# A change to a kernel

A Trainium2 kernel in raw Bass. Each change is traced through the code before it is run; then its result is given, and at the end why.

## The inputs

From the reference program:

~~~python
D_MODEL = 1024
BATCH = 1
SEQ = 256
DEPTH = 1
N_MEM = 256
N_HEADS_A = 8
HEAD_DIM_A = 64
WIDTH_A = N_HEADS_A * HEAD_DIM_A
DILATED_PATTERNS = ((128, 1), (512, 4), (2048, 16))
N_HEADS_B = 8
QK_NOPE_DIM = 64
QK_ROPE_DIM = 32
V_DIM_B = 64
WIDTH_B = N_HEADS_B * V_DIM_B
Q_LORA_RANK = 256
KV_LORA_RANK = 128
ROPE_THETA = 10000.0
MIX_WIDTH = WIDTH_A + WIDTH_B
IN_PROJ_WIDTH = 3 * WIDTH_A + Q_LORA_RANK + KV_LORA_RANK + QK_ROPE_DIM
NUM_BUCKETS = 32
MAX_DISTANCE = 1024
N_HEADS_MEM = 4
HEAD_DIM_MEM = D_MODEL // N_HEADS_MEM
N_EXPERTS = 32
TOP_K = 4
D_EXPERT = D_MODEL
SWIGLU_LIMIT = 7.0
SWIGLU_ALPHA = 1.702
EXPERT_BLOCK = 256
Q_BLOCK = 128
EPS = 1e-6
NEG_INF = -1e30
kernel_name = "hybrid_dilated_mla_moe_encoder"
_drawn_inputs = setup_inputs
def setup_inputs(seed: int = 0) -> dict:
    key = jax.random.key(seed)
    ks = jax.random.split(key, 32)
    f32 = jnp.float32
    L = DEPTH
    def nrm(k, shape, scale):
        return jax.random.normal(k, shape, f32) * scale
    def gain(k, shape):
        return 1.0 + 0.05 * jax.random.normal(k, shape, f32)
    x = nrm(ks[0], (BATCH, SEQ, D_MODEL), 1.0)
    mem = nrm(ks[1], (BATCH, N_MEM, D_MODEL), 1.0)
    positions = (jnp.arange(SEQ, dtype=jnp.int32)[None, :]
                 + jax.random.randint(ks[2], (BATCH, 1), 0, 1024, dtype=jnp.int32))
    return {
        "x": x,
        "mem": mem,
        "positions": positions,
        "g_mix": gain(ks[3], (L, D_MODEL)),
        "w_in": nrm(ks[4], (L, D_MODEL, IN_PROJ_WIDTH), D_MODEL ** -0.5),
        "g_q_a": gain(ks[5], (L, Q_LORA_RANK)),
        "w_q_b": nrm(ks[6], (L, Q_LORA_RANK, N_HEADS_B * (QK_NOPE_DIM + QK_ROPE_DIM)), Q_LORA_RANK ** -0.5),
        "g_kv_a": gain(ks[7], (L, KV_LORA_RANK)),
        "w_kv_b": nrm(ks[8], (L, KV_LORA_RANK, N_HEADS_B * (QK_NOPE_DIM + V_DIM_B)), KV_LORA_RANK ** -0.5),
        "rel_bias": nrm(ks[9], (NUM_BUCKETS, N_HEADS_A), 0.5),
        "g_out_a": gain(ks[10], (L, WIDTH_A)),
        "g_out_b": gain(ks[11], (L, WIDTH_B)),
        "w_o": nrm(ks[12], (L, MIX_WIDTH, D_MODEL), MIX_WIDTH ** -0.5),
        "g_xattn": gain(ks[13], (L, D_MODEL)),
        "g_mem": gain(ks[14], (L, D_MODEL)),
        "w_mq": nrm(ks[15], (L, D_MODEL, D_MODEL), D_MODEL ** -0.5),
        "w_mkv": nrm(ks[16], (L, D_MODEL, 2 * D_MODEL), D_MODEL ** -0.5),
        "w_mo": nrm(ks[17], (L, D_MODEL, D_MODEL), D_MODEL ** -0.5),
        "g_moe": gain(ks[18], (L, D_MODEL)),
        "w_router": nrm(ks[19], (L, D_MODEL, N_EXPERTS), D_MODEL ** -0.5),
        "b_router": nrm(ks[20], (L, N_EXPERTS), 0.01),
        "w_gate_up": nrm(ks[21], (L, N_EXPERTS, D_MODEL, 2 * D_EXPERT), D_MODEL ** -0.5),
        "b_gate_up": nrm(ks[22], (L, N_EXPERTS, 2 * D_EXPERT), 0.02),
        "w_down": nrm(ks[23], (L, N_EXPERTS, D_EXPERT, D_MODEL), D_EXPERT ** -0.5),
        "b_down": nrm(ks[24], (L, N_EXPERTS, D_MODEL), 0.02),
        "g_final": gain(ks[25], (D_MODEL,)),
    }
def setup_inputs(seed=0):
    import zlib
    import numpy as np
    out = dict(_drawn_inputs(seed))
    spreads = {}
    factors = {'g_xattn': 3.959, 'g_mem': 2.746, 'b_gate_up': 6.829, 'b_down': 7.861, 'b_router': 3.597}
    for name, (base, spread) in spreads.items():
        noise = np.random.default_rng([zlib.crc32(name.encode()), seed]).standard_normal(out[name].shape)
        drawn = base * np.exp(spread * noise) if base else spread * noise
        out[name] = __import__('jax').numpy.asarray(drawn.astype(out[name].dtype))
    for name, factor in factors.items():
        out[name] = (out[name] * factor).astype(out[name].dtype)
    return out
~~~

## The kernel

This version passes the check below. Parts that the changes do not touch are left out, as marked.

~~~python
import concourse.bass as bass
from concourse import mybir
from contextlib import ExitStack
import numpy as np
P = 128
D = 1024
SEQ = 256
TT = SEQ // P
KC = D // P
HEADS, DH = 8, 64
WA = HEADS * DH
QL, KVL = 256, 128
ROPE, NOPE = 32, 64
DQB = NOPE + ROPE
ZW = 3 * WA + QL + KVL + ROPE
ZN = ZW // 4
MH, MDH = 4, 256
NB = 32
NE, TOPK = 32, 4
BLK = 64
NOVF = SEQ * TOPK // BLK
NARROW, SMALL = NE - 1, 32
# ... lines 23 to 38 left out
LIMIT, ALPHA = 7.0, 1.702
# ... lines 40 to 44 left out
C_ID = 0
# ... lines 46 to 53 left out
G_MIX, G_X, G_MEM, G_MOE, G_OUT, G_QA, G_KVA = 0, 8, 16, 24, 32, 40, 42
# ... lines 55 to 73 left out
def encoder_kernel(nc, x, xT, mem, memT, pos, pos_col, posk, consts, log_counts, w_in, w_q_b, w_kv_b, rel_cur, rel_prev, w_o,
# ... lines 75 to 82 left out
    with ctx:
        def sb(name, cols, dt=f32):
            return ctx.enter_context(nc.sbuf_tensor(name, [P, cols], dt))
# ... lines 86 to 127 left out
        ident = cst[:, C_ID:C_ID + P]
        def win(k, lo=0, n=ZW):
# ... lines 130 to 157 left out
        xgT = gate_s = col_area(0, 512)
        hT = sig_s = col_area(512, 512)
# ... lines 160 to 166 left out
        up_s = h_s = extra_area(0, 512)
# ... lines 168 to 176 left out
        pick = spl(turn_area(1323, TT * BLK), TT)
        bsel = turn_area(1451, BLK // 2).bitcast(bf16)
# ... lines 179 to 192 left out
        quad = ctx.enter_context(nc.psum_tensor("quad", [P, 2048], f32))
        bank = [quad[:, 512 * i:512 * (i + 1)] for i in range(4)]
# ... lines 195 to 197 left out
        names = """
# ... lines 199 to 208 left out
            xg_copied xgT_mm mask_ready rank_mm gate_in gate_e gates_ready gtT_mm gtT_ready counts_ready
            chunks_used parts_used gathered xg_ready scattered hid_mm hid_ready out_copied gsel_mm gsel_ready
            pick_ready bsel_ready gtok_ready gate_ready sig_ready up_ready gu_ready hmid_ready bgu_ready
            y_done f_sq f_scaled fin_pool fin_act fin_ready
        """.split()
        S = {n: ctx.enter_context(nc.semaphore(n)) for n in names}
# ... lines 215 to 269 left out
        block = ctx.enter_context(nc.Block())
        @block.sync
# ... lines 272 to 393 left out
        @block.scalar
        def _(act):
# ... lines 396 to 421 left out
            def mem_columns(k):
# ... lines 423 to 426 left out
                act.activation(nT[:, k, :], memT_flat[:, k * SEQ:(k + 1) * SEQ], ACT.Copy,
                               scale=gain[:, G_MEM + k:G_MEM + k + 1]).then_inc(S["mT_ready"], 1)
# ... lines 429 to 432 left out
            for i in range(0, 8, 2):
                act.wait_ge(S["z_mm"], i + 1)
                act.activation(z[:, i // 4, (i % 4) * ZN:(i % 4 + 1) * ZN], bank[i][:, 0:ZN], ACT.Copy,
                               scale=stats_of["x"][3][:, i // 4:i // 4 + 1]).then_inc(S["z_act"], 1)
# ... lines 437 to 450 left out
            def mem_values_out(j, b):
                act.wait_ge(S["v_mm"], j + 1)
                t, n = divmod(j, 2)
                act.activation(v_mem[:, t, n * 512:(n + 1) * 512], bank[b][:, :], ACT.Copy,
                               scale=stats_of["mem"][3][:, t:t + 1]).then_inc(S["v_ready"], 1)
# ... lines 456 to 458 left out
            for j in range(4):
                act.wait_ge(S["qb_mm"], j + 1)
                t, n = divmod(j, 2)
                act.activation(qb[:, t, n * 384:(n + 1) * 384], bank[j][:, 0:384], ACT.Copy,
                               scale=stats_of["z"][3][:, t:t + 1]).then_inc(S["qb_ready"], 1)
            for j in range(2):
                act.wait_ge(S["aT_mm"], j + 1)
                act.activation(qT_a[:, 2 * j:2 * j + 2, :], spl(bank[j][:, :], 2), ACT.Copy,
                               scale=-DH ** -0.5).then_inc(S["qTa_ready"], 1)
# ... lines 468 to 472 left out
            for j in range(4):
                act.wait_ge(S["q96_mm"], j + 1)
                act.activation(qT96[0:DQB, 2 * j:2 * j + 2, :], spl(bank[j][0:DQB, :], 2), ACT.Copy,
                               scale=DQB ** -0.5).then_inc(S["q96_ready"], 1)
# ... lines 477 to 479 left out
            def exponentials(c):
# ... lines 481 to 483 left out
                for g in range(2):
                    for t in range(TT):
                        u = 4 * c + 2 * g + t
                        src = score[c % NSET][:, g, t, :] if c < 4 else score_banks[:, c % 2, g, t, :]
                        ins = act.activation(score[c % NSET][:, g, t, :], src, ACT.Exp, bias=nmax[:, u:u + 1],
                                             scale=-1.0 if c < 4 else 1.0, accum_out=den[:, u:u + 1])
# ... lines 490 to 495 left out
            def pair_out(c):
                act.wait_ge(S["pv_mm"], c + 1)
                o = bank[PV_BANKS[c]][:, 0:SEQ]
                act.activation(oT[:, c, :], o, ACT.Copy, scale=gain[:, G_OUT + c:G_OUT + c + 1]).then_inc(S["oT_ready"], 1)
# ... lines 500 to 520 left out
            for j in range(4):
                act.wait_ge(S["qm_mm"], j + 1)
                act.activation(qT_m[:, 2 * j:2 * j + 2, :], spl(bank[4 + j][:, :], 2), ACT.Copy,
                               scale=MDH ** -0.5).then_inc(S["qm_ready"], 1)
            def mem_transposed(v):
                act.wait_ge(S["pmT_mm"], v + 1)
                if v >= 2:
                    act.wait_ge(S["om_mm"], v - 1)
                act.activation(probT_m[:, v % 2, :, :], spl(bank[2 + v % 2][:, :], 2), ACT.Copy).then_inc(S["pmT_ready"], 1)
            def mem_out(v):
                act.wait_ge(S["om_mm"], v + 1)
                act.activation(oT_m[:, 2 * v:2 * v + 2, :], spl(bank[4 + v % 2][:, :], 2), ACT.Copy).then_inc(S["om_ready"], 1)
            act.wait_ge(S["rs_ready"], SCALES["h"])
            for u in range(MH * TT):
                act.wait_ge(S["mmax_ready"], u + 1)
                if u >= NL:
                    act.wait_ge(S["pmT_mm"], (u - NL) // TT + 1)
                act.activation(prob_m[:, u % NL, :], bank[(0, 1, 6, 7)[u % 4]][:, 0:SEQ], ACT.Exp, bias=nm8[:, u:u + 1],
                               scale=stats_of["h"][3][:, u % TT:u % TT + 1],
                               accum_out=dn8[:, u:u + 1]).then_inc(S["em_ready"], 1)
                if u % TT == 1 and u >= 3:
                    mem_transposed(u // TT - 1)
                if u == 7:
                    mem_out(0)
            mem_transposed(MH - 1)
            for v in range(1, MH):
                mem_out(v)
            fetch_table(2, ACT.Sqrt)
            def piece_squared(j):
                t, lo, n = PIECES[j]
                act.wait_ge(S["h2_ready"], j + 1)
                act.activation(bank[PIECE_BANKS[j]][:, 0:n], h[:, t, lo:lo + n], ACT.Square, scale=D ** -0.5,
                               accum_out=piece_sum[j]).then_inc(S["h2_sq"], 1)
            def token_root(t):
                act.wait_ge(S["ms_ready"], MEANS["h2"] + t)
                act.activation(stats_of["h2"][2][:, t:t + 1], stats_of["h2"][1][:, t:t + 1], ACT.Sqrt).then_inc(S["root_ready"], 1)
            for j in range(3):
                piece_squared(j)
            token_root(0)
            for j in range(3, 5):
                piece_squared(j)
            token_root(1)
            def gathered_copy(w):
                act.wait_ge(S["gathered"], w + 2)
                act.activation(xg_s, bank[2][:, :], ACT.Copy).then_inc(S["xg_copied"], 1)
            for t in range(TT):
                act.wait_ge(S["gate_in"], t + 1)
                act.activation(eg[:, t, :], top[:, t, 0:TOPK], ACT.Exp, bias=nmax0[:, t:t + 1],
                               accum_out=esum[:, t:t + 1])
                act.activation(ex[:, t, :], lg[:, t, :], ACT.Exp, bias=nmax0[:, t:t + 1]).then_inc(S["gate_e"], 1)
            for i in range(2):
                act.wait_ge(S["gathered"], i + 1)
                act.activation(xg_s[:, 256 * i:256 * (i + 1)], bank[2 + i][:, 0:256], ACT.Copy).then_inc(S["xg_copied"], 1)
            act.wait_ge(S["gtT_mm"], 1)
            act.activation(gT, bank[4][0:NE, 0:SEQ], ACT.Copy).then_inc(S["gtT_ready"], 1)
            act.wait_ge(S["gtT_ready"], 1)
            act.wait_ge(S["xg_ready"], 2)
            act.wait_ge(S["gsel_ready"], 1)
            for t in range(TT):
                for n in range(2):
                    ins = act.activation(bank[4 + 2 * t + n][:, :], h[:, t, n * 512:(n + 1) * 512], ACT.Copy)
            ins.then_inc(S["out_copied"], 1)
            act.wait_ge(S["counts_ready"], 2)
            items = act.value_load(items_i[0:1, :], min_val=NE, max_val=NITEM - 1)
# ... lines 585 to 595 stand in the diff
                act.activation(gsel, bank[2][:, 0:TT * P], ACT.Copy).then_inc(S["gsel_ready"], 1)
                act.wait_ge(S["chunks_used"], w * NCH + NCH)
                for i in range(2):
                    act.activation(o_s[:, 256 * i:256 * (i + 1)], bank[3][:, 256 * i:256 * (i + 1)],
                                   ACT.Copy).then_inc(S["out_copied"], 1)
# ... lines 601 to 611 stand in the diff
            act.activation(spare[:, 0:512], bank[4][:, :], ACT.Square, scale=D ** -0.5,
                           accum_out=ss[:, 0:1]).then_inc(S["f_sq"], 1)
            act.wait_ge(S["y_done"], 2)
            act.activation(col_area(0, D), y_banks[:, D:2 * D], ACT.Square, scale=D ** -0.5,
                           accum_out=ss[:, 2:3]).then_inc(S["f_sq"], 1)
            root("f", 2)
            for n, gained in ((0, "f_scaled"), (1, "fin_pool")):
                act.wait_ge(S[gained], 2 - n)
                if n == 0:
                    act.wait_ge(S["rs_ready"], SCALES["f"])
                act.activation(h[:, 0, n * 512:(n + 1) * 512], h[:, 0, n * 512:(n + 1) * 512], ACT.Copy,
                               scale=rs[:, 0:1]).then_inc(S["fin_act"], 1)
        @block.gpsimd
        def _(pool):
            pool.wait_ge(S["mem_row_out"], 1)
            for j in range(4):
                pool.wait_ge(S["kT_ready"], j + 1)
                pool.tensor_tensor(kT_mem[:, 2 * j:2 * j + 2, :], kT_mem[:, 2 * j:2 * j + 2, :],
                                   over(mem_row.unsqueeze(1), [P, 2, SEQ]), ALU.mult).then_inc(S["kT_scaled"], 1)
                if j == 2:
                    pool.wait_ge(S["bias_ev"], 8)
                    add_counts(pool, 0, 0)
            pool.wait_ge(S["bias_ev"], 16)
            add_counts(pool, 0, 1)
            pool.wait_ge(S["bias_ev"], 24)
            add_counts(pool, 1, 0)
            for c in range(NPAIR):
                if c % 4:
                    pool.wait_ge(S["osq_ready"], c + 1)
                    if c % 4 > 1:
                        pool.wait_ge(S["oss_pool"], sums_through(c - 1))
                    pool.tensor_tensor(square_sum[:, c // 4, :], square_sum[:, c // 4, :], square_s[:, c % 2, :],
                                       ALU.add).then_inc(S["oss_pool"], 1)
            pool.wait_ge(S["wm_mm"], 5)
            pool.memset(o_s, 0.0)
            pool.memset(gsel, 0.0).then_inc(S["gsel_ready"], 1)
            pool.wait_ge(S["ld_wr"], 32)
            pool.wait_ge(S["f_scaled"], 1)
            pool.tensor_tensor(h[:, 0, 512:D], h[:, 0, 512:D], g_row[:, 512:D], ALU.mult).then_inc(S["fin_pool"], 1)
        @block.vector
        def _(dve):
            links = [0]
            def link(ins):
                links[0] += 1
                ins.then_inc(S["vec_chain"], 1)
                dve.wait_ge(S["vec_chain"], links[0])
            def mean_square(of, n, width):
                ss, ms = stats_of[of][0][:, 0:n], stats_of[of][1][:, 0:n]
                dve.tensor_scalar(ms, ss, 1.0 / width, EPS, ALU.mult, ALU.add).then_inc(S["ms_ready"], 1)
            def refine(of, n):
                ms, y0, rs = (a[:, 0:n] for a in stats_of[of][1:4])
                nw = nwt[:, 0:n]
                dve.wait_ge(S["root_ready"], MEANS[of])
                link(dve.reciprocal(y0, y0))
                link(dve.tensor_tensor(nw, ms, y0, ALU.mult))
                link(dve.scalar_tensor_tensor(nw, nw, -0.5, y0, ALU.mult, ALU.mult))
                if of in SCALES:
                    dve.scalar_tensor_tensor(rs, nw, 1.5, y0, ALU.add, ALU.mult).then_inc(S["rs_ready"], 1)
                    dve.wait_ge(S["rs_ready"], SCALES[of])
                else:
                    link(dve.scalar_tensor_tensor(rs, nw, 1.5, y0, ALU.add, ALU.mult))
                return rs
# ... lines 674 to 703 left out
            link(dve.tensor_scalar(cnt_t, ang, float(1 / (2 * np.pi)), magic, ALU.mult, ALU.add))
            link(dve.tensor_scalar(cnt_t, cnt_t, -magic, None, ALU.add))
# ... lines 706 to 708 left out
            for c in (c1, c2, c3):
                link(dve.scalar_tensor_tensor(ang, cnt_t, -c, ang, ALU.mult, ALU.add))
# ... lines 711 to 713 left out
            dve.tensor_scalar(red, red, -1.0, float(np.pi / 2), ALU.mult, ALU.add).then_inc(S["trig_in"], 1)
# ... lines 715 to 742 left out
            dve.tensor_scalar(ms[:, 0:2], ss[:, 0:2], 1.0 / QL, EPS, ALU.mult, ALU.add)
            dve.tensor_scalar(ms[:, 2:4], ss[:, 2:4], 1.0 / KVL, EPS, ALU.mult, ALU.add).then_inc(S["ms_ready"], 1)
# ... lines 745 to 757 left out
            def rotary_key(t):
# ... lines 759 to 762 left out
                link(dve.tensor_tensor(kd[:, :, NOPE + half:DQB], over(tm[2], full), over(tm[3], full), ALU.add))
            def rotary_query(t):
# ... lines 765 to 767 left out
                dve.tensor_tensor(b, tm[2], tm[3], ALU.add).then_inc(S["rope_ready"], 1)
# ... lines 769 to 785 left out
            def bias_out(f):
# ... lines 787 to 789 left out
                dve.tensor_reduce(bias[:, t, :, k0:k0 + 16].rearrange("p h k -> p k h"),
                                  bank[f % 4][:, 0:384].rearrange("p (k h s) -> p k h s", k=16, s=3), X,
                                  ALU.add).then_inc(S["bias_ev"], 1)
# ... lines 793 to 798 left out
            def score_minima(c):
# ... lines 800 to 804 left out
                for g in range(2):
                    for t in range(TT):
                        u = 4 * c + 2 * g + t
                        ins = dve.tensor_tensor_reduce(score[c % NSET][:, g, t, :], score_banks[:, c % 2, g, t, :],
                                                       bias[:, t, 2 * c + g, :], 1.0, 3.0e38, ALU.add, ALU.min,
# ... lines 810 to 836 left out
            dve.tensor_scalar(stats_of["o"][1], bank[7][:, 0:4], 1.0 / WA, EPS, ALU.mult, ALU.add).then_inc(S["ms_ready"], 1)
# ... lines 838 to 844 left out
            for i, j in enumerate(WO_ORDER):
# ... lines 846 to 855 left out
                dve.scalar_tensor_tensor(hs, bank[WO_BANKS[j]][:, :], rs[:, 2 * t + g:2 * t + g + 1], hs,
                                         ALU.mult, ALU.add).then_inc(S["h_ready"], 1)
# ... lines 858 to 881 left out
            def residual(j):
# ... lines 883 to 885 left out
                dve.tensor_tensor(hs, bank[PIECE_BANKS[j]][:, 0:n], hs, ALU.add).then_inc(S["h2_ready"], 1)
# ... lines 887 to 892 left out
            def partial_mean(j, i):
                ss = piece_sum
                dve.wait_ge(S["h2_sq"], 4)
                link(dve.scalar_tensor_tensor(ss[i], ss[j], EPS, ss[i], ALU.add, ALU.add))
            def token_rs(t):
# ... lines 898 to 900 left out
                if t == 0:
                    dve.scalar_tensor_tensor(ms[:, 0:1], piece_sum[0], EPS, piece_sum[2], ALU.add,
                                             ALU.add).then_inc(S["ms_ready"], 1)
                else:
                    dve.tensor_tensor(ms[:, 1:2], piece_sum[3], piece_sum[4], ALU.add).then_inc(S["ms_ready"], 1)
# ... lines 906 to 908 left out
                link(dve.tensor_scalar(nw, nw, -0.5, 1.5, ALU.mult, ALU.add))
                dve.tensor_tensor(rs[:, t:t + 1], nw, y0[:, t:t + 1], ALU.mult).then_inc(S["rs_ready"], 1)
                dve.wait_ge(S["rs_ready"], SCALES["h2"] + t)
            def top_experts(t):
                dve.wait_ge(S["rt_mm"], t + 1)
                link(dve.scalar_tensor_tensor(lg[:, t, :], bank[t][:, 0:NE], stats_of["h2"][3][:, t:t + 1], brow, ALU.mult,
                                              ALU.add))
# ... lines 916 to 921 left out
                dve.tensor_scalar(nmax0[:, t:t + 1], top[:, t, 0:1], -1.0, None, ALU.mult).then_inc(S["gate_in"], 1)
                link(dve.tensor_scalar(unset[:, t, :], mask_bf[:, t, :], BIG, -BIG, ALU.mult, ALU.add))
            def places(t):
                dve.wait_ge(S["rank_mm"], t + 1)
                link(dve.tensor_tensor(place_e[:, t, :], bank[(7, 4)[t]][:, 0:NE], unset[:, t, :], ALU.add))
            def choose(e, off, tiles=range(TT)):
                for t in tiles:
                    dve.tensor_scalar(pick[:, t, :], cst[:, bass.ds(off + C_IOTA, BLK)], place_e[:, t, bass.ds(e, 1)],
                                      stats_of["h2"][3][:, t:t + 1], ALU.is_equal, ALU.mult).then_inc(S["pick_ready"], 1)
            def choose_bias(e):
                dve.tensor_copy(bsel[0:96, :], over(cst[0:96, bass.ds(e + C_MOD, 1)], [96, BLK])).then_inc(S["bsel_ready"], 1)
            def columns_out(src, c, n):
                halves = gain[:, G_MOE:G_MOE + KC].rearrange("p (n c) -> p c n", n=2)[:, c:c + n, :]
                cols = [a[:, c * P:(c + n) * P].rearrange("p (c n s) -> p c n s", c=n, n=2) for a in (xgT, src)]
                dve.tensor_tensor(cols[0], cols[1], over(halves.unsqueeze(3), [P, n, 2, BLK]), ALU.mult).then_inc(S["xg_ready"], 1)
# ... lines 937 to 959 left out
            cnt = bank[4][:, NE:2 * NE]
            link(dve.tensor_scalar(extra, cnt, float(BLK), None, ALU.is_gt))
            for m in range(2, SEQ // BLK):
                link(dve.scalar_tensor_tensor(extra, cnt, float(m * BLK), extra, ALU.is_gt, ALU.add))
            dve.tensor_copy(last_cnt, cnt[:, NARROW:NE])
            dve.tensor_copy(last0_i, extra[:, 0:1])
            dve.tensor_scalar(first_i, extra[:, 0:1], 1.0, None, ALU.add).then_inc(S["counts_ready"], 1)
            dve.wait_ge(S["gate_e"], 2)
            link(dve.reciprocal(ersum, esum))
            for t in range(TT):
                dve.scalar_tensor_tensor(gates_e[:, t, :], ex[:, t, :], ersum[:, t:t + 1], mask_bf[:, t, :], ALU.mult,
                                         ALU.mult).then_inc(S["gates_ready"], 1)
            dve.wait_ge(S["xgT_mm"], 1)
            columns_out(bank[2][:, 256:512], 0, 2)
            dve.wait_ge(S["xgT_mm"], 2)
            columns_out(bank[3], 2, 2)
            own = extra[:, NARROW:NE]
            link(dve.tensor_scalar(own, last_cnt, 1.0 / SMALL, -0.5 - 0.5 / SMALL, ALU.mult, ALU.add))
            link(dve.tensor_scalar(own, own, magic, None, ALU.add))
            link(dve.tensor_scalar(own, own, -magic, 0.0, ALU.add, ALU.max))
            link(dve.tensor_reduce(total_f, extra, X, ALU.add))
            dve.tensor_scalar(items_i, total_f, float(NE), None, ALU.add).then_inc(S["counts_ready"], 1)
            link(dve.tensor_scalar(cum, extra, 1.0, None, ALU.add))
            a, b = cum, cum2
            for s in (1, 2, 4, 8, 16):
                dve.tensor_copy(b[:, 0:s], a[:, 0:s])
                link(dve.tensor_tensor(b[:, s:NE], a[:, s:NE], a[:, 0:NE - s], ALU.add))
                a, b = b, a
            ends = a
            dve.tensor_copy(end_i, ends)
            dve.tensor_scalar(last_i, ends, -1.0, None, ALU.add).then_inc(S["ends_ready"], 1)
            item = cst[:, C_ITEM:C_ITEM + NITEM]
            def item_table(lo, n):
                full, it, part = [P, n, NE], item[:, lo:lo + n], ge_ends[:, 0:n, :]
                eid, beg = eid_f[:, lo:lo + n], beg_f[:, lo:lo + n]
                link(dve.tensor_tensor(part, over(it.unsqueeze(2), full), over(ends.unsqueeze(1), full), ALU.is_ge))
                link(dve.tensor_reduce(eid, part, X, ALU.add))
                link(dve.tensor_tensor(part, part, over(ends.unsqueeze(1), full), ALU.mult))
                link(dve.tensor_reduce(beg, part, X, ALU.max))
                dve.tensor_scalar(eid_i[:, lo:lo + n], eid, float(NE - 1), None, ALU.min)
                link(dve.tensor_tensor(beg, it, beg, ALU.subtract))
                rows = rows_f[:, 0:n]
                link(dve.tensor_scalar(rows, eid, float(NARROW), 1.0, ALU.is_lt, ALU.add))
                link(dve.scalar_tensor_tensor(off_i[:, lo:lo + n], beg, float(SMALL), rows, ALU.mult, ALU.mult))
            def place_gates(w, block):
                copies = P // block
                e_now = dve.value_load(eid_i[0:1, bass.ds(w, 1)], min_val=0, max_val=NE - 1)
                off_now = dve.value_load(off_i[0:1, bass.ds(w, 1)], min_val=0, max_val=SEQ - block)
                for t in range(TT):
                    ins = dve.tensor_scalar(gtok[:, t, :].rearrange("p (n s) -> p n s", n=copies),
                                            over(cst[:, bass.ds(off_now + C_IOTA, block)].unsqueeze(1), [P, copies, block]),
                                            place_e[:, t, bass.ds(e_now, 1)], gates_e[:, t, bass.ds(e_now, 1)], ALU.is_equal,
                                            ALU.mult)
                ins.then_inc(S["gtok_ready"], 1)
            def choose_next(w):
                nxt = w + 1
                e_nxt = dve.value_load(eid_i[0:1, bass.ds(nxt, 1)], min_val=0, max_val=NE - 1)
                off_nxt = dve.value_load(off_i[0:1, bass.ds(nxt, 1)], min_val=0, max_val=SEQ - SMALL)
                dve.wait_ge(S["gathered"], w + 2)
                choose(e_nxt, off_nxt)
                dve.wait_ge(S["chunks_used"], w * NCH + 1)
                choose_bias(e_nxt)
# ... lines 1022 to 1037 stand in the diff
                gathered_out(w + 1)
                place_gates(w, block)
            item_table(0, 4)
            dve.wait_ge(S["counts_ready"], 2)
            items = dve.value_load(items_i[0:1, :], min_val=NE, max_val=NITEM - 1)
            whole_item(0)
            dve.wait_ge(S["gsel_mm"], 1)
            for lo, n in ((4, 12), (16, 16), (32, 16), (48, 4)):
                item_table(lo, n)
            wide = dve.value_load(end_i[0:1, NARROW - 1:NARROW], min_val=NARROW, max_val=NITEM - 1)
            with dve.Fori(1, wide) as w:
                whole_item(w)
            with dve.Fori(wide, items) as w:
                whole_item(w, SMALL)
            ss, ms, y0, rs = stats_of["f"]
            def out_scaled(t, n):
                dve.scalar_tensor_tensor(h[:, t, n * 512:(n + 1) * 512], bank[4 + 2 * t + n][:, :], rs[:, t:t + 1],
                                         g_row[:, n * 512:(n + 1) * 512], ALU.mult, ALU.mult).then_inc(S["fin_ready"], 1)
            ss4 = ss[:, 0:4].rearrange("p (t n) -> p t n", n=2)
            dve.memset(ss[:, 3:4], 0.0)
            dve.wait_ge(S["ld_wr"], 32)
            dve.wait_ge(S["y_done"], 1)
            link(dve.tensor_copy(h[:, 0, 512:D], bank[5][:, :]))
            dve.tensor_tensor_reduce(spare[:, 512:D], h[:, 0, 512:D], bank[5][:, :], 1.0 / D, 0.0, ALU.mult, ALU.add,
                                     ss[:, 1:2]).then_inc(S["f_scaled"], 1)
            dve.wait_ge(S["f_sq"], 1)
            dve.tensor_tensor(h[:, 0, 0:512], bank[4][:, :], g_row[:, 0:512], ALU.mult).then_inc(S["f_scaled"], 1)
            dve.wait_ge(S["f_scaled"], 2)
            dve.wait_ge(S["f_sq"], 2)
            dve.scalar_tensor_tensor(ms[:, 0:2], ss4[:, :, 0], EPS, ss4[:, :, 1], ALU.add, ALU.add).then_inc(S["ms_ready"], 1)
            rs = refine("f", 2)
            out_scaled(1, 0)
            out_scaled(1, 1)
        @block.tensor
        def _(pe):
            mm = pe.matmul
            pe.wait_ge(S["warm_ready"], 1)
            for i in range(9):
                mm(bank[7][:, :], warm[:, 0:P], warm[:, :], start=True, stop=True)
            for k in range(KC):
                pe.wait_ge(S["xT_ready"], k + 1)
                pe.wait_ge(ld_eighth[k], 16)
                for t, n in ([(t, n) for n in range(4) for t in range(TT)] if k == 0 else
                             [(t, n) for t in range(TT) for n in range(4)]):
                    if k == 0 and (t, n) == (0, 2):
                        pe.wait_ge(S["ld_half"], 16)
                    ins = mm(bank[4 * t + n][:, 0:ZN], nT[:, k, t * P:(t + 1) * P], win(k, n * ZN, ZN),
                             start=(k == 0), stop=(k == KC - 1))
                    if k == KC - 1:
                        ins.then_inc(S["z_mm"], 1)
                    elif (t, n) == (TT - 1, 3):
                        ins.then_inc(S["xT_used"], 1)
            pe.wait_ge(S["ld_cst"], 32)
            def latent_columns():
                pe.wait_ge(S["z_act"], 4)
                pe.wait_ge(S["z_vec"], 4)
                for c in range(3):
                    for t in range(TT):
                        ins = pe.transpose(bank[6 + c // 2][:, c % 2 * SEQ + t * P:c % 2 * SEQ + (t + 1) * P],
                                           z[:, t, 3 * WA + c * P:3 * WA + (c + 1) * P], ident)
                ins.then_inc(S["zT_mm"], 1)
            def memory_row():
                pe.wait_ge(S["mem_rs"], 1)
                for t in range(TT):
                    ins = mm(bank[0][:, t * P:(t + 1) * P], over(stats_of["mem"][3][:, t:t + 1], [P, P]), ident,
# ... lines 1103 to 1140 left out
            for c in range(8):
                if c % 2 == 0:
                    pe.wait_ge(S["qb_ready"], c // 2 + 1)
                for t in range(TT):
                    ins = pe.transpose(bank[c // 2][:, c % 2 * SEQ + t * P:c % 2 * SEQ + (t + 1) * P],
                                       z[:, t, c * P:(c + 1) * P], ident)
# ... lines 1147 to 1184 left out
            for src, first, done in ((qb, 0, S["q96_mm"]), (k96, 4, S["k96_mm"])):
# ... lines 1186 to 1188 left out
                for j in range(4):
                    if not first:
                        pe.wait_ge(S["bias_ev"], 29 + j)
                    for hd in (2 * j, 2 * j + 1):
                        for t in range(TT):
                            ins = pe.transpose(bank[first + j][0:DQB, hd % 2 * SEQ + t * P:hd % 2 * SEQ + (t + 1) * P],
                                               src[:, t, hd * DQB:(hd + 1) * DQB], ident)
# ... lines 1196 to 1211 left out
            def probs_transposed(c):
# ... lines 1213 to 1216 left out
                for g in range(2):
                    for t in range(TT):
                        for m in range(TT):
                            ins = pe.transpose(bank[4 + g][:, m * SEQ + t * P:m * SEQ + (t + 1) * P],
                                               score[c % NSET][:, g, t, m * P:(m + 1) * P], ident)
# ... lines 1222 to 1250 left out
            def mixed_columns(t, b):
                pe.wait_ge(S["h_ready"], 3 * t + 4 + b)
                for j in range(4):
                    c = 4 * b + j
                    ins = pe.transpose(bank[2 * t + b][:, j * P:(j + 1) * P], h[:, t, c * P:(c + 1) * P], ident)
# ... lines 1256 to 1331 left out
            def mem_probs(hd):
# ... lines 1333 to 1335 left out
                for t in range(TT):
                    for m in range(TT):
                        ins = pe.transpose(bank[2 + hd % 2][:, m * SEQ + t * P:m * SEQ + (t + 1) * P],
                                           prob_m[:, (2 * hd + t) % NL, m * P:(m + 1) * P], ident)
# ... lines 1340 to 1376 left out
            def columns(i):
                t, lo, n = PIECES[i]
                pe.wait_ge(S["h2_ready"], i + 1)
                for c in range(n // P):
                    ins = pe.transpose(bank[COLUMN_BANKS[i]][:, c * P:(c + 1) * P], h[:, t, lo + c * P:lo + (c + 1) * P], ident)
# ... lines 1382 to 1409 left out
            def first_gather(t, i):
                for n in range(2):
                    lo = n * 512 + i * 256
                    ins = mm(bank[2 + i][n * BLK:(n + 1) * BLK, 0:256], pick[:, t, :], h[:, t, lo:lo + 256],
# ... lines 1414 to 1426 left out
            mm(bank[4][:, 0:NE], ones_bf[:, :], mask_bf[:, 0, :], start=True, stop=False)
            mm(bank[4][:, 0:NE], up_bf[:, :], mask_bf[:, 1, :], start=False, stop=True)
            mm(bank[4][:, NE:2 * NE], ones_bf[:, :], mask_bf[:, 0, :], start=True, stop=False)
            mm(bank[4][:, NE:2 * NE], ones_bf[:, :], mask_bf[:, 1, :], start=False, stop=True).then_inc(S["rank_mm"], 1)
            def gather():
                for t in range(TT):
                    for n in range(2):
                        ins = mm(bank[2][n * BLK:(n + 1) * BLK, :], pick[:, t, :], h[:, t, n * 512:(n + 1) * 512],
                                 start=(t == 0), stop=(t == TT - 1))
                ins.then_inc(S["gathered"], 1)
            def gathered_columns(w):
                pe.wait_ge(S["xg_copied"], w + 2)
                for c in range(4):
                    ins = pe.transpose(bank[3][:, c * P:(c + 1) * P], xg_s[:, c * P:(c + 1) * P], ident)
                ins.then_inc(S["xgT_mm"], 1)
            def scatter():
                for t in range(TT):
                    for n in range(2):
                        lo = n * BLK
                        ins = mm(bank[4 + 2 * t + n][:, :], gsel[lo:lo + BLK, t * P:(t + 1) * P], o_s[lo:lo + BLK, :],
                                 start=False, stop=False, skip_group_check=True)
                return ins
            def last_scatter(t, i):
                a, b = 256 * i, 256 * (i + 1)
                for n in range(2):
                    lo = n * BLK
                    ins = mm(bank[4 + 2 * t + n][:, a:b], gsel[lo:lo + BLK, t * P:(t + 1) * P], o_s[lo:lo + BLK, a:b],
                             start=False, stop=True, skip_group_check=True)
                return ins
            def hidden_rows(n, block):
                b, lo = divmod(n * block, P)
                return bank[b][lo:lo + block, :]
            def biases(w, block=BLK):
                pe.wait_ge(S["bsel_ready"], w + 1)
                for n in range(4):
                    mm(hidden_rows(n, block), bsel[0:96, 0:block], bgu[0:96, n * 512:(n + 1) * 512], start=True, stop=False)
            def chunk_in(j):
                if pair_second(j):
                    j -= 1
                if j not in ld_tail:
                    pe.wait_ge(ld_slot[j % NSLOT], 16 * (loads_before(j) + pieces(j)))
            def quarter_in(j, q):
                if j in ld_tail:
                    pe.wait_ge(ld_tail[j][q], 32)
            def item(w, j, block=BLK):
                pe.wait_ge(S["xg_ready"], w + 1)
                for k in range(KC):
                    if k == 2:
                        pe.wait_ge(S["xg_ready"], w + 2)
                    if k % ROWS == 0:
                        chunk_in(j + k // ROWS)
                    for n in range(4):
                        if n % 2 == 0:
                            quarter_in(j + k // ROWS, k % ROWS * 2 + n // 2)
                        lo = k % 4 * P + k // 4 * BLK
                        ins = mm(hidden_rows(n, block), xgT[:, lo:lo + block],
                                 up_rows(j, k)[:, n * 512:(n + 1) * 512], start=False, stop=(k == KC - 1))
                        if j < LEAD * NCH and n % 2 and 2 * (k % ROWS) + n // 2 < 3:
                            ins.then_inc(S["parts_used"], 1)
                    if k % ROWS == ROWS - 1:
                        ins.then_inc(S["chunks_used"], 1)
                    if block == SMALL:
# ... lines 1489 to 1501 stand in the diff
                pe.wait_ge(S["out_copied"], w * 2 + 1)
                gather()
                scatter().then_inc(S["scattered"], 1)
                gathered_columns(w + 1)
            def between(w, k):
                if k == 1:
                    pe.wait_ge(S["gsel_ready"], w + 1)
                    pe.wait_ge(S["pick_ready"], w * TT + 2 * TT)
                    gather()
                if k == 3:
                    pe.wait_ge(S["out_copied"], w * 2 + 1)
                    scatter().then_inc(S["scattered"], 1)
                if k == 5:
# ... lines 1515 to 1520 stand in the diff
                        pe.wait_ge(S["gtok_ready"], w + 1)
                        for t in range(TT):
                            ins = pe.transpose(bank[2][:, t * P:(t + 1) * P],
                                               gtok[:, t, :], ident)
                        ins.then_inc(S["gsel_mm"], 1)
                    if f % (2 * ROWS) == 0:
                        chunk_in(j + NGU + f // (2 * ROWS))
                    quarter_in(j + NGU + f // (2 * ROWS), f % (2 * ROWS))
                    lo, sums = f % 4 * P + f // 4 * block, BLK // block
                    lhs = hT[:, lo:lo + block]
                    for n in range(2):
                        row = n * BLK + f % sums * block
                        ins = mm(bank[3][row:row + block, :], lhs,
                                 down_rows(j, f)[:, n * 512:(n + 1) * 512], start=(f < sums), stop=(f >= KC - sums))
                    if j < LEAD * NCH and f % (2 * ROWS) < 2 * ROWS - 1:
                        ins.then_inc(S["parts_used"], 1)
                    if f % (2 * ROWS) == 2 * ROWS - 1:
                        ins.then_inc(S["chunks_used"], 1)
            def end_of(e):
                return pe.value_load(end_i[0:1, e:e + 1], min_val=1, max_val=NITEM - 1)
            biases(0)
            pe.wait_ge(S["pick_ready"], 2)
            first_gather(1, 0).then_inc(S["gathered"], 1)
            first_gather(1, 1).then_inc(S["gathered"], 1)
            pe.wait_ge(S["counts_ready"], 1)
            zeros_in(4)
            for i in range(2):
                pe.wait_ge(S["xg_copied"], i + 1)
                for c in range(2 * i, 2 * i + 2):
                    lo = 256 + c % 2 * P
                    ins = pe.transpose(bank[2 + i][:, lo:lo + P], xg_s[:, c * P:(c + 1) * P], ident)
                ins.then_inc(S["xgT_mm"], 1)
            pe.wait_ge(S["gates_ready"], 2)
            for t in range(TT):
                ins = mm(bank[4][0:NE, t * P:(t + 1) * P], gates_e[:, t, :], ident, start=False, stop=False,
                         skip_group_check=True)
            ins.then_inc(S["gtT_mm"], 1)
            pe.wait_ge(S["counts_ready"], 1)
            first = pe.value_load(first_i[0:1, :], min_val=1, max_val=NITEM - 1)
            with pe.Fori(0, first) as w:
                item(w, 0)
            def down_biases():
                pe.wait_ge(S["gtT_ready"], 1)
                pe.wait_ge(S["ld_late"], 64)
                for t in range(TT):
                    for n in range(2):
                        ins = mm(bank[4 + 2 * t + n][:, :], gT[:, t * P:(t + 1) * P], bdn[:, n * 512:(n + 1) * 512],
                                 start=False, stop=False, skip_group_check=True)
            pe.wait_ge(S["ends_ready"], 1)
            for e in range(1, NE):
                if e == NE // 2:
                    down_biases()
                if e == NARROW:
                    for n in range(4):
                        mm(hidden_rows(n, BLK), up_bf[0:96, 0:BLK], bgu[0:96, n * 512:(n + 1) * 512], start=False, stop=True)
                    biases(end_of(e - 1), SMALL)
                with pe.Fori(end_of(e - 1), end_of(e)) as w:
                    item(w, e * NCH, BLK if e < NARROW else SMALL)
            items = end_of(NE - 1)
            pe.wait_ge(S["gsel_ready"], items + 1)
            pe.wait_ge(S["out_copied"], items * 2)
            for t in range(TT):
# ... lines 1583 to 1586 left out
def kernel(x, mem, positions, g_mix, w_in, g_q_a, w_q_b, g_kv_a, w_kv_b, rel_bias, g_out_a, g_out_b, w_o,
# ... lines 1588 to 1598 left out
    def by_group(w):
        w = np.asarray(w).reshape(KC, P, D).transpose(1, 0, 2)
        groups = [w[:, :, lo:hi].reshape(P, -1) for lo, hi in ((0, 512), (512, 768), (768, 1024))]
# ... lines 1602 to 1609 left out
    ins = {
        "x": np.asarray(x)[0], "xT": np.concatenate([gains, by_column(np.asarray(x)[0])], axis=1), "mem": np.asarray(mem)[0], "memT": by_column(np.asarray(mem)[0]), "pos": pos, "pos_col": pos.reshape(TT, P).T,
        "posk": np.repeat(pos.reshape(SEQ // 4, 4).T, NB, axis=0),
        "consts": consts, "log_counts": log_counts,
        "w_in": w_in[0], "w_q_b": w_q_b[0], "w_kv_b": w_kv_b[0],
        "rel_cur": np.tile(rel_cur, (P // NB, 1)), "rel_prev": np.tile(rel_prev, (P // NB, 1)),
# ... lines 1616 to 1629 left out
~~~

## The check

Each version is built for the chip and then run in the instruction-level simulator with its race detector on. The run must end, and the outputs must be finite and agree with the reference within bounds. A version can fail by a data race, a semaphore race, a deadlock, NaN or inf, wrong values, a read of memory that it has not written, or a refusal by the build. The simulator fills memory that was never written with NaN and refuses most reads of bytes that still belong to an earlier tile.

## Change 1, to the kernel above

~~~diff
--- before.py
+++ after.py
@@ -585,11 +585,13 @@
             act.wait_ge(S["ends_ready"], 1)
             wide = act.value_load(end_i[0:1, NARROW - 1:NARROW], min_val=NARROW, max_val=NITEM - 1)
             def sigmoids(w):
-                act.wait_ge(S["gate_ready"], w + 1)
-                act.activation(sig_s, gate_s, ACT.Sigmoid, scale=ALPHA).then_inc(S["sig_ready"], 1)
-            def rest_of_item(w):
-                act.wait_ge(S["hid_mm"], w + 1)
                 for i in range(2):
+                    lo, hi = 256 * i, 256 * (i + 1)
+                    act.wait_ge(S["gate_ready"], w * 2 + (i + 1))
+                    act.activation(sig_s[:, lo:hi], gate_s[:, lo:hi], ACT.Sigmoid, scale=ALPHA).then_inc(S["sig_ready"], 1)
+            def rest_of_item(w, block):
+                for i in range(2):
+                    act.wait_ge(S["hid_mm"], w * 2 + (2 if block == BLK else i + 1))
                     act.activation(hT[:, 256 * i:256 * (i + 1)], bank[2][:, 256 * i:256 * (i + 1)], ACT.Copy).then_inc(S["hid_ready"], 1)
                 act.wait_ge(S["gsel_mm"], w + 1)
                 act.wait_ge(S["scattered"], w + 1)
@@ -601,11 +603,11 @@
             with act.Fori(0, wide) as w:
                 sigmoids(w)
                 gathered_copy(w + 1)
-                rest_of_item(w)
+                rest_of_item(w, BLK)
             with act.Fori(wide, items) as w:
                 gathered_copy(w + 1)
                 sigmoids(w)
-                rest_of_item(w)
+                rest_of_item(w, SMALL)
             fetch_table(4, ACT.Sqrt)
             ss, ms, y0, rs = stats_of["f"]
             act.wait_ge(S["y_done"], 1)
@@ -1022,16 +1024,18 @@
             def activated(w, block):
                 n = 2 * block
                 gate_in, up_in = bank[0][0:n, :], bank[1][:, :] if block == BLK else bank[0][n:2 * n, :]
-                gate, up, sig, hid = gate_s[0:n, :], up_s[0:n, :], sig_s[0:n, :], h_s[0:n, :]
                 dve.wait_ge(S["chunks_used"], w * NCH + NGU)
-                dve.tensor_scalar(gate, gate_in, LIMIT, None, ALU.min).then_inc(S["gate_ready"], 1)
-                dve.tensor_scalar(up, up_in, LIMIT, -LIMIT, ALU.min, ALU.max).then_inc(S["up_ready"], 1)
-                dve.wait_ge(S["gate_ready"], w + 1)
-                dve.wait_ge(S["up_ready"], w + 1)
-                dve.scalar_tensor_tensor(up, up, 1.0, gate, ALU.add, ALU.mult).then_inc(S["gu_ready"], 1)
-                dve.wait_ge(S["sig_ready"], w + 1)
-                dve.wait_ge(S["gu_ready"], w + 1)
-                dve.tensor_tensor(hid, up, sig, ALU.mult).then_inc(S["hmid_ready"], 1)
+                for i in range(2):
+                    lo, hi = 256 * i, 256 * (i + 1)
+                    gate, up, sig, hid = gate_s[0:n, lo:hi], up_s[0:n, lo:hi], sig_s[0:n, lo:hi], h_s[0:n, lo:hi]
+                    dve.tensor_scalar(gate, gate_in[:, lo:hi], LIMIT, None, ALU.min).then_inc(S["gate_ready"], 1)
+                    dve.tensor_scalar(up, up_in[:, lo:hi], LIMIT, -LIMIT, ALU.min, ALU.max).then_inc(S["up_ready"], 1)
+                    dve.wait_ge(S["gate_ready"], w * 2 + (i + 1))
+                    dve.wait_ge(S["up_ready"], w * 2 + (i + 1))
+                    dve.scalar_tensor_tensor(up, up, 1.0, gate, ALU.add, ALU.mult).then_inc(S["gu_ready"], 1)
+                    dve.wait_ge(S["sig_ready"], w * 2 + (i + 1))
+                    dve.wait_ge(S["gu_ready"], w * 2 + (i + 1))
+                    dve.tensor_tensor(hid, up, sig, ALU.mult).then_inc(S["hmid_ready"], 1)
             def whole_item(w, block=BLK):
                 choose_next(w)
                 activated(w, block)
@@ -1489,13 +1493,17 @@
                         between(w, k)
                 if block == BLK:
                     ahead_of_activations(w)
-                pe.wait_ge(S["hmid_ready"], w + 1)
-                for c in range(4):
+                hidden_columns(w, 0)
+                if block == BLK:
+                    hidden_columns(w, 1)
+                    biases(w + 1, block)
+                pe.wait_ge(S["xg_ready"], w + 3)
+                down(w, j, block)
+            def hidden_columns(w, i):
+                pe.wait_ge(S["hmid_ready"], w * 2 + (i + 1))
+                for c in (2 * i, 2 * i + 1):
                     ins = pe.transpose(bank[2][:, c * P:(c + 1) * P], h_s[:, c * P:(c + 1) * P], ident)
                 ins.then_inc(S["hid_mm"], 1)
-                biases(w + 1, block)
-                pe.wait_ge(S["xg_ready"], w + 3)
-                down(w, j, block)
             def ahead_of_activations(w):
                 pe.wait_ge(S["gsel_ready"], w + 1)
                 pe.wait_ge(S["pick_ready"], w * TT + 2 * TT)
@@ -1515,6 +1523,9 @@
                     gathered_columns(w + 1)
             def down(w, j, block):
                 for f in range(KC):
+                    if f == 2 and block == SMALL:
+                        hidden_columns(w, 1)
+                        biases(w + 1, block)
                     if f in (0, 2):
                         pe.wait_ge(S["hid_ready"], w * 2 + (f // 2 + 1))
                     if f == KC - 2:
~~~

### Trace

1. Hunks in order.
 - ACT `sigmoids`: two 256-column halves of `sig_s`/`gate_s`, waits `gate_ready >= w*2+i+1`, two `sig_ready` increments per item.
 - ACT `rest_of_item(w, block)`: `hid_mm` wait moves inside the loop, `w*2+2` for BLK and `w*2+i+1` for SMALL. The two ACT loops pass BLK and SMALL.
 - DVE `activated`: the gate/up/hid chain runs per half. `gate_ready`, `up_ready`, `gu_ready` and `hmid_ready` each count two per item.
 - PE `item`: the four transposes into bank 2 become `hidden_columns(w, i)`, two each with one `hid_mm`. BLK issues both halves and `biases(w+1)` before `down`; SMALL issues half 0 before it.
 - PE `down`: SMALL issues half 1 and `biases(w+1)` at `f == 2`.

2. Counts. For w=0, DVE raises `gate_ready` to 1 and 2, and ACT waits for 1 then 2. For w=31 it reaches 63 and 64, matching `w*2 + (i+1)`. The item index is global across BLK and SMALL loops, and both code paths give two increments of every changed semaphore. `hid_mm` rises by two per item in either path, so ACT's value 64 for a BLK w=31 is met by that item's second half, and 63 then 64 for a SMALL w=31. Printed waiters on the changed names are all rewritten. The body of `gathered_out` is left out, so nothing is claimed about it beyond its `columns_out` increment of `xg_ready`.

3. Aliases: `xgT = gate_s`, `hT = sig_s`, `up_s = h_s`. Can ACT's early `hT` write in SMALL destroy `sig_s` that DVE still needs? ACT writes `hT[:, 0:256]` after `hid_mm >= w*2+1`, which follows the transposes, which follow `hmid_ready >= w*2+1`, the completion of DVE's read of `sig_s[:, 0:256]`. DVE may still read `sig_s[:, 256:512]`, which are other columns. Half 1 of `hT` waits for `hid_mm >= w*2+2`, after `hmid_ready >= w*2+2`. Ordered.

4. Can sigmoid half 1 run after an `hT` write, clobbering it? ACT issues `sigmoids(w)` in full before `rest_of_item` in both loops, and DVE's half 0 and half 1 products each wait for their `sig_ready`. The half 1 columns of `hT` come after `hmid_ready` w*2+2, so after sigmoid 1 completed. The next item's sigmoid waits for a gate that DVE writes only after `chunks_used >= (w+1)*NCH + NGU`; PE reaches that count after every `down(w)` matmul that reads `hT`. No overlap.

5. `gate_s` over `xgT`. DVE's first gate write follows `chunks_used >= w*NCH + NGU`, when all gate-up matmuls that read `xgT` have completed. The later `gathered_out(w + 1)` rewrites these bytes. Both readers are done by then: the sigmoid by `sig_ready >= w*2+2`, and DVE's own `scalar_tensor_tensor` by `gu_ready >= w*2+2`. In SMALL the sigmoid covers all 128 partitions while the gate covers 64; the other rows hold finite `xgT` bytes and are held by the same `sig_ready` wait.

6. DVE chain. The Trainium skill warns that same-engine read-after-write needs a semaphore. Within a half, `gate` and `up` are waited for before `gu`, and `gu` before `hid`. Half 1's writes touch columns 256:512, while half 0's pending `hid` touches 0:256. `h_s` is rewritten by the next item only after PE passes its transposes, so after `hmid_ready`. Both inputs of each two-tensor operation start at partition 0. In SMALL, n=64: `up_in` is `bank[0][64:128]` and `gate_in` `bank[0][0:64]`; the column slices are element aligned and each DVE operation has at most one PSUM input.

7. `h_s` halves on PE. Half 0 transposes read columns 0:256 of all 128 rows while DVE writes columns 256:512. Disjoint bytes; rows 64:128 in SMALL were written by the BLK items, at least item 0.

8. Bank 2 collision? In SMALL, ACT reads `bank[2][:, 0:256]` while PE could write 256:512 of the same bank, which the skill counts as a PSUM collision even at other columns. PE's path between is `xg_ready >= w+3`, then at `f == 0` a wait `hid_ready >= w*2+1`, raised when ACT's half 0 copy completes. Only after that does `f == 2` issue `hidden_columns(w, 1)`. PE then stops at `hid_ready >= w*2+2` before going further, and the gate-selection transposes into bank 2 come at f=6. For BLK, both pairs are transposed back to back, and ACT waits for w*2+2 even for i=0, so that branch is exactly what keeps the engines apart. Before half 0, bank 2 held the gathered rows; the gathered columns waited for `xg_copied`, so that read is done. Nothing collides.

9. Banks 0 and 1. DVE reads half 1 while PE transposes half 0 into bank 2 and, in SMALL, runs f=0,1 into bank 3. `biases(w + 1)`, the next writer of bank 0/1, follows the `hmid_ready >= w*2+2` wait inside `hidden_columns(w, 1)` in both branches. That implies both `gate_in` and `up_in` halves were read. Bank 3 was read by `gathered_out`, released by `xg_ready >= w+3` before `down`.

10. Accumulation. Bank 3 has an open group at f=0,1 when transposes hit bank 2 and biases hit bank 0. `first_mm` clears only the bank it writes, so bank 3's partial sums survive. `hT` slices: f=0 gives `lo`=0, f=1 gives 128, both in half 0; f=2 gives 256, after half 1 is ready; f=4 in SMALL gives 32, half 0 again. Values agree.

11. Cycle check, SMALL. PE waits for `xg_ready` w+3 before issuing half 1. Does DVE need half 1 transposed to reach `gathered_out(w+1)`? DVE needs only `sig_ready`, and ACT serves both sigmoids before its `hid_mm` waits. ACT's earlier `gathered_copy(w + 1)` depends on the gather of `between(w, 1)`, already issued. So DVE arrives, PE proceeds through f=0,1, and half 1 follows. `bsel_ready >= w+2` comes from `choose_next(w)`, before `activated`. The next bias choice waits for `chunks_used >= (w+1)*NCH+1`, after the moved `biases(w+1)` has read `bsel`. No cycle.

12. BLK to SMALL border: the last BLK item calls `biases(w+1, BLK)`, then the unchanged code closes and reissues with SMALL; counts are unaffected.

13. Weighing: no fault found. The riskiest access is the SMALL half 1 transpose into bank 2 beside ACT's half 0 copy, closed by `pe.wait_ge(S["hid_ready"], w * 2 + (f // 2 + 1))` at f=0. The forecast is that the version passes.

Verdict before the run: it passes the check (chance of passing: 90 in 100).

### Result

The version passed the check.

## Why change 1 passed

A near version failed with a data race:

~~~text
PsumBankConflict: PSUM bank conflict (core 0): PE WRITE(quad) and the earlier DVE READ(quad) both use PSUM bank 0, partitions 0-31, and nothing orders them: the earlier instruction is DVE instruction #816 and engine PE is only synchronized with DVE instructions through #815.
Prior Instruction I-2457 : DVE TensorScalarPtr out=[dt.float32@work_set+320:[[4672, 64], [1, 256]]] in=[dt.float32@quad_set+256:[[2048, 64], [1, 256]], 7] op0=AluOpType.min reverse0=False op1=AluOpType.bypass reverse1=False apply_transpose=False is_tensor_scalar_addr=False is_scalar_tensor_tensor=False is_tensor_tensor_scan=False negate_second_output=False  update:S[gate_ready]++1
[cut]
~~~

From that version to this one:

~~~diff
--- before.py
+++ after.py
@@ -1497,5 +1497,5 @@
                 if block == BLK:
                     hidden_columns(w, 1)
-                biases(w + 1, block)
+                    biases(w + 1, block)
                 pe.wait_ge(S["xg_ready"], w + 3)
                 down(w, j, block)
@@ -1524,6 +1524,7 @@
             def down(w, j, block):
                 for f in range(KC):
-                    if f == 1 and block == SMALL:
+                    if f == 2 and block == SMALL:
                         hidden_columns(w, 1)
+                        biases(w + 1, block)
                     if f in (0, 2):
                         pe.wait_ge(S["hid_ready"], w * 2 + (f // 2 + 1))
~~~

The weak point is the narrow branch, `block == SMALL`. There `hidden_rows` puts all four bias matmuls of `biases(w + 1, block)` into bank 0, where DVE still reads `gate_in` and `up_in` by halves.

The near version called `biases` straight after `hidden_columns(w, 0)`, when PE had waited only for `hmid_ready` to reach w*2+1. In `activated`, that increment belongs to half 0's `tensor_tensor`, and the next DVE instruction is half 1's gate `tensor_scalar`.

The message fits. The unordered DVE read is a `min` over 64 partitions at `quad_set+256`, 256 columns, updating `gate_ready`, and PE is ordered only through the instruction before it, #815. The PE write's line is cut; partitions 0-31 of bank 0 make the first bias matmul likely.

The passing version issues the narrow `biases` at `f == 2`, behind `hidden_columns(w, 1)`, whose `pe.wait_ge(S["hmid_ready"], w * 2 + (i + 1))` asks for w*2+2. Half 1's product needs `gu_ready`, so both bank 0 reads have finished.

The rule is in the message and in the Trainium skill's PSUM page: TensorE and VectorE may not touch one bank and quadrant together, even at different columns.

The other change, `f == 1` to `f == 2`, does not bear on this message.

The trace in hindsight. The forecast was right. Step 9 decided it: the moved `biases(w + 1)` follows the w*2+2 wait in both branches, which is what the near version lacked.

One sentence of step 9 is false: DVE reads half 1 while PE "runs f=0,1 into bank 3". `down` starts after `xg_ready >= w+3`; at w=0 the two printed `columns_out` calls give 2, so the third likely comes from `gathered_out(1)`, which `whole_item` calls after `activated`. By then DVE's half 1 reads are over. The conclusion of step 9 is unaffected.

Steps 9 and 11 lean on the left-out body of `gathered_out`. The pass settles, in the simulator, the bank 2 and deadlock questions of steps 8 and 11; a run on the chip is not run.

To carry over. When a consumer's work on a PSUM bank is split into halves, check that the next writer of that bank is ordered after the last half's read, unless that read itself waits for the writer: otherwise a wait met by the first half leaves the second half's read in the same bank and quadrant unordered.
